# A change to a kernel

A Trainium2 kernel in raw Bass for eight cores. Each change is traced through the code before it is run; then its result is given, and at the end why.

## The inputs

From the reference program:

~~~python
D_MODEL = 1024
BATCH = 2
SEQ = 8192
DEPTH = 1
GRID_W = 64
HEAD_DIM = 64
A_Q_HEADS = 8
A_KV_HEADS = 2
A_GROUP = A_Q_HEADS // A_KV_HEADS
A_WIDTH = A_Q_HEADS * HEAD_DIM
B_HEADS = 4
B_V_DIM = 2 * HEAD_DIM
B_WIDTH = B_HEADS * B_V_DIM
ROPE_THETA = 10000.0
AXIAL_THETA = 10000.0
Q_BLOCK = 128
NORM_EPS = 1e-6
D_FF = -(-8 * D_MODEL // (3 * 256)) * 256
SPLIT_SIZES = (
    A_Q_HEADS * HEAD_DIM,
    A_KV_HEADS * HEAD_DIM,
    A_KV_HEADS * HEAD_DIM,
    B_HEADS * 2 * HEAD_DIM,
    B_HEADS * 2 * HEAD_DIM,
    B_HEADS * B_V_DIM,
    D_MODEL,
    D_MODEL,
)
IN_WIDTH = sum(SPLIT_SIZES)
def setup_inputs(seed: int = 0) -> dict:
    key = jax.random.key(seed)
    ks = jax.random.split(key, 20)
    def nrm(k, shape, scale):
        return jax.random.normal(k, shape, jnp.float32) * scale
    def gain(k, shape):
        return 1.0 + 0.02 * jax.random.normal(k, shape, jnp.float32)
    return {
        "x": nrm(ks[0], (BATCH, SEQ, D_MODEL), 1.0),
        "norm_mix": gain(ks[1], (DEPTH, D_MODEL)),
        "w_in": nrm(ks[2], (DEPTH, D_MODEL, IN_WIDTH), D_MODEL ** -0.5),
        "q_norm_a": gain(ks[3], (DEPTH, HEAD_DIM)),
        "k_norm_a": gain(ks[4], (DEPTH, HEAD_DIM)),
        "lambda_q1": nrm(ks[5], (DEPTH, HEAD_DIM), 0.1),
        "lambda_k1": nrm(ks[6], (DEPTH, HEAD_DIM), 0.1),
        "lambda_q2": nrm(ks[7], (DEPTH, HEAD_DIM), 0.1),
        "lambda_k2": nrm(ks[8], (DEPTH, HEAD_DIM), 0.1),
        "subln_b": gain(ks[9], (DEPTH, B_V_DIM)),
        "w_proj_a": nrm(ks[10], (DEPTH, A_WIDTH, D_MODEL), A_WIDTH ** -0.5),
        "w_proj_b": nrm(ks[11], (DEPTH, B_WIDTH, D_MODEL), B_WIDTH ** -0.5),
        "w_out": nrm(ks[12], (DEPTH, D_MODEL, D_MODEL), D_MODEL ** -0.5),
        "norm_ffn": gain(ks[13], (DEPTH, D_MODEL)),
        "w_gate_ffn": nrm(ks[14], (DEPTH, D_MODEL, D_FF), D_MODEL ** -0.5),
        "w_up_ffn": nrm(ks[15], (DEPTH, D_MODEL, D_FF), D_MODEL ** -0.5),
        "w_down_ffn": nrm(ks[16], (DEPTH, D_FF, D_MODEL), D_FF ** -0.5),
        "norm_final": gain(ks[17], (D_MODEL,)),
    }
~~~

## The kernel

This version passes the check below. Parts that the changes do not touch are left out, as marked.

~~~python
import math
from collections import namedtuple
from contextlib import ExitStack
import numpy as np
import concourse.bass as bass
import concourse.mybir as mybir
from concourse.bass_utils import run_bass_kernel_spmd
F32 = mybir.dt.float32
BF16 = mybir.dt.bfloat16
AF = mybir.ActivationFunctionType
ALU = mybir.AluOpType
AX = mybir.AxisListType
S = 8192
D = 1024
# ... lines 15 to 18 left out
NVEC = 3 * 1024 + 2 * 64 + 256
# ... lines 20 to 29 left out
def bc_mid(ap2d, h):
    (ps, pn), (s, n) = ap2d.ap
    return bass.AP(ap2d.tensor, ap2d.offset, [[ps, pn], [0, h], [s, n]])
def bc_last(ap2d, n):
    (ps, pn), (s, h) = ap2d.ap
    return bass.AP(ap2d.tensor, ap2d.offset, [[ps, pn], [s, h], [0, n]])
def bc_heads(ap3d, h):
    (ps, pn), (s0, n0), (s1, n1) = ap3d.ap
    return bass.AP(ap3d.tensor, ap3d.offset, [[ps, pn], [s0, n0], [0, h], [s1, n1]])
def heads(ap, h):
    return ap.rearrange("p (h d) -> p h d", h=h)
def wview(w, p=128):
    return w.ap().rearrange("(c p) n -> p c n", p=p)
# ... lines 43 to 45 left out
    def put(self, name, shape, dt):
        n = 4 if dt == F32 else 2
        for k in shape[1:]:
            n *= k
        t = self.nc.alloc_sbuf_tensor_at(name, shape, dt, offset=self.off)
        self.off += (n + 63) // 64 * 64
        assert self.off <= SBUF_END, (name, self.off)
        return t
    def many(self, k, name, shape, dt):
        return [self.put(f"{name}{i}", shape, dt) for i in range(k)]
def Sems(nc, es, prefix, names):
    return namedtuple("Sems", names)(*[es.enter_context(nc.semaphore(prefix + n)) for n in names.split()])
def build_program():
    nc = bass.Bass("TRN2", target_bir_lowering=False)
    def din(name, shape, dt=F32):
        return nc.dram_tensor(name, shape, dt, kind="ExternalInput")
    x_all = din("x_all", [S, D])
    tab_all = din("tab_all", [S, 256])
    w_kva = din("w_kva", [D, 256])
    w_kvb = din("w_kvb", [D, 1024])
    w_q = din("w_q", [D, 1024])
    w_g = din("w_g", [D, 2048])
    w_pa = din("w_pa", [512, D])
    w_pb = din("w_pb", [512, D])
    w_out = din("w_out", [D, D])
    w_gate = din("w_gate", [D, DFF])
    w_up = din("w_up", [D, DFF])
    w_down = din("w_down", [DFF, D])
    vecs = din("vecs", [1, NVEC])
    subln_col = din("subln_col", [128, 1])
    ident_in = din("ident", [128, 128])
    out = nc.dram_tensor("out", [NOWN, D], F32, kind="ExternalOutput")
    kT_scr = nc.dram_tensor("kT_scr", [128, 5 * S], BF16, kind="Internal")
    vA_scr = nc.dram_tensor("vA_scr", [128, 64 * 130], BF16, kind="Internal")
    vB_scr = nc.dram_tensor("vB_scr", [128, 64 * 512], BF16, kind="Internal")
    xT_scr = nc.dram_tensor("xT_scr", [S, D], BF16, kind="Internal")
    g_scr = nc.dram_tensor("g_scr", [NOWN, 2048], BF16, kind="Internal")
    lA_scr = nc.dram_tensor("lA_scr", [16, 4 * 512], F32, kind="Internal")
    lB_scr = nc.dram_tensor("lB_scr", [16, 5 * 512], F32, kind="Internal")
    r_scr = nc.dram_tensor("r_scr", [32, 1024], F32, kind="Internal")
    ss_scr = nc.dram_tensor("ss_scr", [16, 512], F32, kind="Internal")
    rs_scr = nc.dram_tensor("rs_scr", [16, 512], F32, kind="Internal")
    wpa_scr = nc.dram_tensor("wpa_scr", [128, 4 * D], BF16, kind="Internal")
    wpb_scr = nc.dram_tensor("wpb_scr", [128, 4 * D], BF16, kind="Internal")
    wout_scr = nc.dram_tensor("wout_scr", [128, 8 * D], BF16, kind="Internal")
    wgate_scr = [nc.dram_tensor(f"wgate_scr{i}", [128, 8 * WIDTH[i]], BF16, kind="Internal") for i in range(6)]
    wup_scr = [nc.dram_tensor(f"wup_scr{i}", [128, 8 * WIDTH[i]], BF16, kind="Internal") for i in range(6)]
    wdown_scr = nc.dram_tensor("wdown_scr", [128, 22 * D], BF16, kind="Internal")
    x2_scr = nc.dram_tensor("x2_scr", [NOWN, D], F32, kind="Internal")
    with ExitStack() as es:
        es.enter_context(nc.allow_low_precision("bf16 matmul operands, fp32 accumulation"))
        PS = [es.enter_context(nc.psum_tensor(f"ps{i}", [128, 1024], F32)) for i in range(4)]
        m = SbufMap(nc, SBUF_FIRST)
        vec_b = m.put("vec_b", [128, NVEC], F32)
        ident_f = m.put("ident_f", [128, 128], F32)
        ident = m.put("ident_b", [128, 128], BF16)
        ones_f = m.put("ones_f", [128, 128], F32)
        ones_b = m.put("ones_b", [128, 128], BF16)
        eps_t = m.put("eps_t", [128, 1], F32)
# ... lines 105 to 114 stand in the diff
        gk_b = vec_b[:, 3136:3200]
        neglam_col = cst[:, 4:5]
        gcol = cst[:, 5:6]
        eps_col = eps_t[:, 0:1]
        qT_all = U1
        h2T = U1
        oaT = U2[:, 0:4 * NOWN].rearrange("p (h n) -> p h n", h=4)
        obT = U2[:, 4 * NOWN:8 * NOWN].rearrange("p (h n) -> p h n", h=4)
# ... lines 123 to 132 stand in the diff
        def const_dve(dve):
            dve.memset(ones_f[:], 1.0)
            dve.memset(ones_b[:], 1.0)
            dve.memset(eps_t[:], EPS)
            dve.wait_ge(c.idin, 16)
            dve.tensor_copy(ident[:], ident_f[:]).then_inc(c.ident, 1)
        def const_lam_dve(dve):
            dve.wait_ge(c.loaded, 32)
            dve.tensor_tensor(out=lam_w[:, 0:64], in0=vec_b[:, 3200:3264], in1=vec_b[:, 3264:3328], op=ALU.mult)
            dve.tensor_tensor(out=lam_w[:, 64:128], in0=vec_b[:, 3328:3392], in1=vec_b[:, 3392:3456], op=ALU.mult).then_inc(c.dve, 1)
            dve.wait_ge(c.dve, 1)
            dve.tensor_reduce(out=cst[:, 0:2], in_=lam_w[:].rearrange("p (a n) -> p a n", a=2), axis=AX.X, op=ALU.add).then_inc(c.dve, 1)
        def const_lam2_dve(dve):
            dve.wait_ge(c.act, 1)
# ... lines 147 to 149 left out
            dve.tensor_scalar(out=cst[:, 5:6], in0=cst[:, 5:6], scalar1=1.0 - LAMBDA_INIT, scalar2=None, op0=ALU.mult).then_inc(c.dve, 1)
# ... lines 151 to 156 left out
        k_xt = m.many(4, "xt", [128, D], F32)
        k_junk = m.put("xjunk", [128, D], BF16)
        k_xg = m.many(3, "xg", [128, D], BF16)
        k_xT = m.many(4, "xT", [128, 8, 128], BF16)
# ... lines 161 to 166 left out
        k_zA = m.many(2, "zA", [128, 4, 128], F32)
        k_kg = m.put("kg", [128, 4, 128], F32)
        k_u1 = m.put("u1", [128, 512], F32)
        k_u2 = m.put("u2", [128, 512], F32)
        k_sqA = m.put("sqA", [128, 512], F32)
# ... lines 172 to 178 left out
        Wg = m.put("Wg", [128, 8, 2048], BF16)
# ... lines 180 to 182 left out
        k_ln = m.put("xln", [128, 4], F32)
        gx = m.put("gx", [128, 128], F32)
        xTo = [U2[:, i * 1024:(i + 1) * 1024].rearrange("p (c n) -> p c n", c=8) for i in range(4)]
        kstA = [U2[:, 6144 + i * 512:6656 + i * 512] for i in range(2)]
        k_postA = [U2[:, 7168 + i * 512:7680 + i * 512].rearrange("p (t c) -> p t c", t=4) for i in range(2)]
        WkvA = U2[:, 4096:6144].rearrange("p (c n) -> p c n", c=8)
        WkvB = U2[:, 8192:16384].rearrange("p (c n) -> p c n", c=8)
        Wq = U2[:, 16384:24576].rearrange("p (c n) -> p c n", c=8)
        q_Z = PS[0]
        pT_ap = PS[1][:, 0:512].bitcast(BF16)
        k_z = [PS[1][:, 512:768], PS[3][:, 512:768]]
        q_G = [PS[2][:, 0:512], PS[2][:, 512:1024]]
        pQT_ap = PS[3][:, 0:512].bitcast(BF16)
        pKT_ap = PS[3][:, 0:256].bitcast(BF16)
# ... lines 197 to 208 stand in the diff
        def xT_place(t):
            if t % 4 == 0:
                return xTo[t // 4 % 4], kxw[t // 4 % 4], t // 16
            n = t - t // 4 - 1
            return k_xT[n % 4], kxo[n % 4], n // 4
        def GATES(it):
            g, r = it // 4 - LAG, it % 4
# ... lines 216 to 237 stand in the diff
                        pool.wait_ge(c.loaded, 32)
                    pool.wait_ge(k.zA, 4 * (g + 1))
                    if g >= 1:
                        pool.wait_ge(k.u2, g)
                    pool.tensor_tensor(out=heads(k_kg[:].rearrange("p t c -> p (t c)"), 8), in0=heads(k_zA[g % 2][:].rearrange("p t c -> p (t c)"), 8),
                                       in1=bc_mid(gk_b, 8), op=ALU.mult).then_inc(k.kg, 1)
                if it >= 4 * LAG and it % 4 == 0:
                    qg_pool_tabx(pool, it // 4 - LAG)
            for g in range((NT + 4) // 4 - LAG + 1, NQ):
                qg_pool_tabx(pool, g)
        def qg_pool_tabx(pool, g):
            if g == 0:
                pool.wait_ge(k.gx, 1)
            pool.wait_ge(qt[g % 2], 16 * (g // 2 + 1))
            if g >= 2:
                pool.wait_ge(q.tA, g - 1)
            pool.tensor_tensor(out=q_tabx[g % 2][:], in0=q_tab[g % 2][:, 0:128], in1=gx[:], op=ALU.mult).then_inc(q.tabx, 1)
        def kv_load_tab(sp, g):
            if g >= 2:
                sp.wait_ge(k.u2, g - 1)
# ... lines 258 to 263 left out
        def kv_store_xT(sp, t):
            buf, sem, _ = xT_place(t)
            sp.wait_ge(k.xTe, t + 1)
            sp.dma_start(out=xT_scr.ap()[t * 128:(t + 1) * 128, :], in_=buf[:].rearrange("p c n -> p (c n)") if t % 4 else buf.rearrange("p c n -> p (c n)")).then_inc(sem, 16)
        def kv_store_vA(sp, g):
            sp.wait_ge(k.vA, 4 * (g + 1))
            sp.dma_start(out=vA_scr.ap()[:, g * 520:(g + 1) * 520], in_=vstA[g % 2][:].rearrange("p t c -> p (t c)")).then_inc(kvo[g % 2], 16)
        def kv_store_kT(sp, g):
            sp.wait_ge(k.kTe, g + 1)
# ... lines 273 to 276 left out
        def kv_sp(sp):
            for s_ in range(NIT + 5):
                t = s_
                if t < NT:
                    if t >= 4:
                        sp.wait_ge(k.xg, t - 3)
                        sp.wait_ge(k.ssq, t - 3)
                    sp.dma_start(out=k_xt[t % 4][:], in_=x_all.ap()[t * 128:(t + 1) * 128, :]).then_inc(kx[t % 4], 16)
# ... lines 285 to 309 left out
        def at_load0(sp, part):
            if part == 0:
                sp.wait_ge(k.xg, NT)
                sp.wait_ge(k.ssq, NT)
                sp.wait_ge(k.z, NT)
                sp.wait_ge(k.xT, NT)
# ... lines 316 to 320 left out
                sp.wait_ge(kko[1], 16 * (NG // 2 - 1))
                sp.dma_start(out=kTs[0][:, 0:14 * 512], in_=kT_scr.ap()[:, 0:14 * 512]).then_inc(akv[0], 16)
                sp.dma_start(out=Vs[0][:], in_=vA_scr.ap()).then_inc(akv[0], 16)
            else:
                sp.wait_ge(kko[0], 16 * (NG // 2))
                sp.wait_ge(kko[1], 16 * (NG // 2))
                sp.dma_start(out=kTs[0][:, 14 * 512:S], in_=kT_scr.ap()[:, 14 * 512:S]).then_inc(a.klate, 16)
        def kv_pe_T(pe, t):
            pe.wait_ge(k.xg, t + 1)
            if t >= 1:
                pe.wait_ge(k.xTe, t)
            for cc in range(8):
                ins = pe.transpose(pT_ap[:, cc * 128:(cc + 1) * 128], k_xg[t % 3][:, cc * 128:(cc + 1) * 128], ident[:])
            ins.then_inc(k.xT, 1)
        def kv_pe_z(pe, t):
# ... lines 336 to 342 stand in the diff
                ins = pe.matmul(k_z[t % 2], lhsT=xT[:, cc, :], rhs=WkvA[:, cc, :], start=(cc == 0), stop=(cc == 7))
            ins.then_inc(k.z, 1)
        def kv_pe_kT(pe, g):
            pe.wait_ge(k.postA, g + 1)
            if g >= 2:
                pe.wait_ge(q.qTe, g - 1)
            elif g >= 1:
                pe.wait_ge(k.kTe, g)
            for jj in range(4):
                ins = pe.transpose(pKT_ap[:, jj * 128:(jj + 1) * 128], k_postA[g % 2][:, jj, :], ident[:])
            ins.then_inc(k.kT, 1)
# ... lines 354 to 360 stand in the diff
                pe.wait_ge(q.tB, g)
            for cc in range(8):
                pe.matmul(q_Z[:, 0:512], lhsT=xT[:, cc, :], rhs=Wq[:, cc, 0:512], start=(cc == 0), stop=(cc == 7))
                ins = pe.matmul(q_Z[:, 512:1024], lhsT=xT[:, cc, :], rhs=Wq[:, cc, 512:1024], start=(cc == 0), stop=(cc == 7))
            ins.then_inc(q.z, 1)
# ... lines 366 to 372 stand in the diff
                ins = pe.matmul(q_G[n % 2], lhsT=xT[:, cc, :], rhs=Wg[:, cc, (n % 4) * 512:(n % 4 + 1) * 512], start=(cc == 0), stop=(cc == 7))
            ins.then_inc(q.g, 1)
        def qg_pe_qT(pe, g):
            pe.wait_ge(q.postB, g + 1)
            pe.wait_ge(q.postA, g + 1)
            if g + 2 <= NG:
                pe.wait_ge(k.kTe, min(g + 2, NG))
            else:
                pe.wait_ge(q.qTe, g)
            for b in range(8):
                src = q_postA[g % 2] if b < 4 else q_postB[g % 2]
                ins = pe.transpose(pQT_ap[:, b * 128:(b + 1) * 128], src[:, (b % 4) * 128:(b % 4 + 1) * 128], ident[:])
            ins.then_inc(q.qT, 1)
        def kv_pe(pe):
            pe.wait_ge(c.ident, 1)
            kv_pe_T(pe, 0)
            for it in range(NIT):
                G, r = it // 4, it % 4
                g = G - LAG
                if it + 1 < NT:
                    kv_pe_T(pe, it + 1)
                if it < NT:
                    kv_pe_z(pe, it)
# ... lines 396 to 401 left out
                for n in GATES(it):
                    qg_pe_gate(pe, n)
        def kv_act_ssq(act, t):
            act.wait_ge(kx[t % 4], 16 * (t // 4 + 1))
            if t >= 1:
                act.wait_ge(k.ssq, t)
            act.activation(out=k_junk[:], in_=k_xt[t % 4][:], func=AF.Square, accum_out=k_ss[:, t:t + 1]).then_inc(k.ssq, 1)
        def kv_act_rs(act, g):
            four = slice(4 * g, 4 * g + 4)
            act.wait_ge(k.ssq, 4 * g + 4)
            if g >= 1:
                act.wait_ge(k.rsx, g)
            act.activation(out=k_ln[:], in_=k_ss[:, four], func=AF.Ln, scale=1.0 / D, bias=eps_col).then_inc(k.lnx, 1)
            act.wait_ge(k.lnx, g + 1)
            act.activation(out=k_rs[:, four], in_=k_ln[:], func=AF.Exp, scale=-0.5).then_inc(k.rsx, 1)
        def kv_act_hrs(act, g):
            act.wait_ge(k.hsum, g + 1)
            if g >= 1:
                act.wait_ge(k.hrs, g)
            act.activation(out=k_hs[:, 8:16], in_=k_hs[:, 0:8], func=AF.Ln, scale=1.0 / 64, bias=eps_col).then_inc(k.hln, 1)
            act.wait_ge(k.hln, g + 1)
            if g >= 1:
                act.wait_ge(k.postA, g)
            act.activation(out=k_hs[:, 16:24], in_=k_hs[:, 8:16], func=AF.Exp, scale=-0.5).then_inc(k.hrs, 1)
        def qg_act_hrs(act, g):
            act.wait_ge(q.hsum, g + 1)
            if g >= 1:
                act.wait_ge(q.hrs, g)
            act.activation(out=q_hs[:, 8:16], in_=q_hs[:, 0:8], func=AF.Ln, scale=1.0 / 64, bias=eps_col).then_inc(q.hln, 1)
            act.wait_ge(q.hln, g + 1)
            if g >= 1:
                act.wait_ge(q.postA, g)
            act.activation(out=q_hs[:, 16:24], in_=q_hs[:, 8:16], func=AF.Exp, scale=-0.5).then_inc(q.hrs, 1)
# ... lines 435 to 440 left out
        def kv_act(act):
            act.wait_ge(c.ident, 1)
            for t in range(4):
                kv_act_ssq(act, t)
            for it in range(NIT):
                G, r = it // 4, it % 4
# ... lines 447 to 456 left out
                if r == 1:
                    if 0 <= g < NQ:
                        act.wait_ge(q.z, g + 1)
                        if g >= 1:
                            act.wait_ge(q.hsum, g)
                        act.activation(out=q_sq[:], in_=q_Z[:, 0:512], func=AF.Square, scale=k_rs[:, 4 * g:4 * g + 1]).then_inc(q.sq, 1)
                    if 2 <= G < NG + 2:
                        n = G - 2
                        act.wait_ge(k.kT, n + 1)
                        if n >= 2:
                            act.wait_ge(kko[n % 2], 16 * (n // 2))
                        act.activation(out=kstA[n % 2], in_=pKT_ap, func=AF.Copy).then_inc(k.kTe, 1)
                    if 1 <= G < NG + 1:
                        n = G - 1
                        act.wait_ge(k.zA, 4 * (n + 1))
                        if n >= 1:
                            act.wait_ge(k.hsum, n)
                        act.activation(out=k_sqA[:], in_=k_zA[n % 2][:].rearrange("p t c -> p (t c)"), func=AF.Square).then_inc(k.sqA, 1)
# ... lines 475 to 480 stand in the diff
                if it + 4 < NT:
                    kv_act_ssq(act, it + 4)
        def kv_dve_xT(dve, t):
            buf, sem, before = xT_place(t)
            dve.wait_ge(k.xT, t + 1)
            if before:
                dve.wait_ge(sem, 16 * before)
                if t % 4:
                    told = [u for u in range(t) if u % 4 and u - u // 4 - 1 == t - t // 4 - 1 - 4][0]
                    dve.wait_ge(k.z, told + 1)
                else:
                    dve.wait_ge(q.g, 4 * (t // 4 - 4) + 4)
            dve.tensor_copy(buf[:].rearrange("p c n -> p (c n)") if t % 4 else buf.rearrange("p c n -> p (c n)"), pT_ap).then_inc(k.xTe, 1)
        def kv_dve_z(dve, t):
            g, j = t // 4, t % 4
            rs = k_rs[:, t:t + 1]
            zA = k_z[t % 2]
            dve.wait_ge(k.z, t + 1)
            if j == 0:
                dve.wait_ge(k.rsx, g + 1)
                if g >= 2:
                    dve.wait_ge(kvo[g % 2], 16 * (g // 2))
                    dve.wait_ge(k.kg, g - 1)
                    dve.wait_ge(k.sqA, g - 1)
            dve.tensor_scalar(out=k_zA[g % 2][:, j, :], in0=zA[:, 0:128], scalar1=rs, scalar2=None, op0=ALU.mult).then_inc(k.zA, 1)
            dve.tensor_scalar(out=heads(vstA[g % 2][:, j, :], 2)[:, :, 0:64], in0=heads(zA[:, 128:256], 2), scalar1=rs, scalar2=None,
                              op0=ALU.mult).then_inc(k.vA, 1)
        def kv_dve_norm(dve, g):
            tab = k_tab[g % 2]
            dve.wait_ge(k.sqA, g + 1)
            if g >= 1:
                dve.wait_ge(k.hln, g)
            dve.tensor_reduce(out=k_hs[:, 0:8], in_=heads(k_sqA[:], 8), axis=AX.X, op=ALU.add).then_inc(k.hsum, 1)
            dve.wait_ge(k.kg, g + 1)
            dve.wait_ge(kt[g % 2], 16 * (g // 2 + 1))
            if g >= 1:
                dve.wait_ge(k.postA, g)
            for half in range(2):
# ... lines 519 to 522 left out
                dve.tensor_tensor(out=u14, in0=kg4, in1=bc_heads(tab[:, two, 0:64], 2), op=ALU.mult)
                dve.tensor_tensor(out=u24[:, :, :, 0:32], in0=kg4[:, :, :, 32:64], in1=bc_heads(tab[:, two, 64:96], 2), op=ALU.mult)
                ins = dve.tensor_tensor(out=u24[:, :, :, 32:64], in0=kg4[:, :, :, 0:32], in1=bc_heads(tab[:, two, 96:128], 2), op=ALU.mult)
            ins.then_inc(k.u2, 1)
            dve.wait_ge(k.u2, g + 1)
            dve.tensor_tensor(out=k_u1[:], in0=k_u1[:], in1=k_u2[:], op=ALU.add).then_inc(k.usum, 1)
        def kv_dve_post(dve, g):
            dve.wait_ge(k.usum, g + 1)
            dve.wait_ge(k.hrs, g + 1)
            if g >= 2:
                dve.wait_ge(k.kT, g - 1)
            dve.tensor_tensor(out=heads(k_postA[g % 2].rearrange("p t c -> p (t c)"), 8), in0=heads(k_u1[:], 8),
                              in1=bc_last(k_hs[:, 16:24], 64), op=ALU.mult).then_inc(k.postA, 1)
        def qg_dve_rope(dve, z, tab, rs, sem):
            z3, t13, t23 = heads(z, 8), heads(k_t1[:], 8), heads(k_t2[:], 8)
            dve.scalar_tensor_tensor(out=t13, in0=z3, scalar=rs, in1=bc_mid(tab[:, 0:64], 8), op0=ALU.mult, op1=ALU.mult)
            dve.scalar_tensor_tensor(out=t23[:, :, 0:32], in0=z3[:, :, 32:64], scalar=rs, in1=bc_mid(tab[:, 64:96], 8), op0=ALU.mult, op1=ALU.mult)
            dve.scalar_tensor_tensor(out=t23[:, :, 32:64], in0=z3[:, :, 0:32], scalar=rs, in1=bc_mid(tab[:, 96:128], 8),
                                     op0=ALU.mult, op1=ALU.mult).then_inc(sem, 1)
        def qg_dve_B(dve, g):
            dve.wait_ge(q.sq, g + 1)
            if g >= 1:
                dve.wait_ge(q.hln, g)
            dve.tensor_reduce(out=q_hs[:, 0:8], in_=heads(q_sq[:], 8), axis=AX.X, op=ALU.add).then_inc(q.hsum, 1)
            dve.wait_ge(qt[g % 2], 16 * (g // 2 + 1))
            if g >= 1:
                dve.wait_ge(q.usum, g)
# ... lines 550 to 554 left out
        def qg_dve_A(dve, g):
# ... lines 556 to 559 left out
            if g >= 2:
                dve.wait_ge(q.postA, g - 1)
            dve.tensor_tensor(out=q_uq[g % 2][:], in0=k_t1[:], in1=k_t2[:], op=ALU.add).then_inc(q.usum, 1)
        def qg_dve_post(dve, g):
            dve.wait_ge(q.usum, g + 1)
            dve.wait_ge(q.hrs, g + 1)
            if g >= 2:
                dve.wait_ge(q.qT, g - 1)
            dve.tensor_tensor(out=heads(q_postA[g % 2][:], 8), in0=heads(q_uq[g % 2][:], 8), in1=bc_last(q_hs[:, 16:24], 64), op=ALU.mult).then_inc(q.postA, 1)
        def kv_dve(dve):
            dve.memset(vstA[0][:], 1.0)
            dve.memset(vstA[1][:], 1.0).then_inc(k.ones, 1)
            dve.wait_ge(k.ones, 1)
            kv_dve_xT(dve, 0)
            for it in range(NIT):
                G, r = it // 4, it % 4
                g = G - LAG
                if it + 1 < NT:
                    kv_dve_xT(dve, it + 1)
                if it == 5:
                    const_lam_dve(dve)
                    dve.tensor_copy(gx[:, 0:64], gq_b)
                    dve.tensor_copy(gx[:, 64:96], vec_b[:, 3104:3136])
                    dve.tensor_copy(gx[:, 96:128], vec_b[:, 3072:3104]).then_inc(k.gx, 1)
                if it == 12:
                    const_lam2_dve(dve)
                if 0 <= it - 1 < NT:
                    kv_dve_z(dve, it - 1)
# ... lines 588 to 597 left out
        def after_front(e):
            e.wait_ge(q.qTe, NQ)
            e.wait_ge(q.gst, 4 * NQ)
            e.wait_ge(k.kTe, NG)
            e.wait_ge(q.postA, NQ)
# ... lines 603 to 641 left out
        jx = [es.enter_context(nc.semaphore(f"j_xin{i}")) for i in range(3)]
        jvo = [es.enter_context(nc.semaphore(f"j_vout{i}")) for i in range(2)]
        jko = [es.enter_context(nc.semaphore(f"j_kout{i}")) for i in range(2)]
        jb = Sems(nc, es, "j_", "z vB zk post kT kTe")
        akv = [es.enter_context(nc.semaphore(f"a_kv{i}")) for i in range(2)]
        a = Sems(nc, es, "a_", "klate s p half pv lb acc oc oev lev lout l8 sum8 l2 r8 rsc rb oaT L0 l0c ddy dds dsq ss ssc sso c4 cln crs rso rsb obT")
# ... lines 648 to 674 left out
        def job_store_k(sp, gr):
            sp.wait_ge(jb.kTe, 4 * (gr + 1))
            sp.dma_start(out=kT_scr.ap()[:, S:5 * S].rearrange("p (b n) -> p b n", b=4)[:, :, gr * 512:(gr + 1) * 512], in_=j_k[gr % 2]).then_inc(jko[gr % 2], 16)
        def at_sp_sums(sp, ch):
            sp.wait_ge(a.lev, ch + 1)
            if ch < 16:
# ... lines 681 to 684 left out
                sp.dma_start(out=l8[:, 0:4, :], in_=bass.AP(lA_scr, ch * 2048, [[4, 128], [512, 4], [1, 4]])).then_inc(a.l8, 16)
            else:
# ... lines 687 to 692 left out
                sp.dma_start(out=l8[:], in_=bass.AP(lB_scr, n * 2560, [[4, 128], [512, 5], [1, 4]])).then_inc(a.l8, 16)
        def at_sp_recip(sp, ch):
            sp.wait_ge(a.r8, ch + 1)
            sp.dma_start(out=bass.AP(r_scr, ch * 1024, [[4, 128], [512, 2], [1, 4]]), in_=r8[:]).then_inc(a.rsc, 16)
# ... lines 697 to 701 left out
            sp.dma_start(out=r_f[:], in_=bass.AP(r_scr, ch * 1024, [[0, 128], [1, 1024]])).then_inc(a.rb, 16)
        def at_sp_ss(sp, n):
# ... lines 704 to 708 left out
            sp.dma_start(out=c4[:, 0, :], in_=bass.AP(ss_scr, n * 512, [[4, 128], [1, 4]])).then_inc(a.c4, 16)
        def at_sp_rs(sp, n):
            sp.wait_ge(a.crs, n + 1)
            sp.dma_start(out=bass.AP(rs_scr, n * 512, [[4, 128], [1, 4]]), in_=c4[:, 2, :]).then_inc(a.rso, 16)
# ... lines 713 to 715 left out
            sp.dma_start(out=rs_f[:], in_=bass.AP(rs_scr, n * 512, [[0, 128], [1, 512]])).then_inc(a.rsb, 16)
# ... lines 717 to 780 left out
            pe.wait_ge(a.dsq, n + 1)
            pe.wait_ge(a.l0c, n + 1)
            pe.matmul(ss_ap, lhsT=ones_f[:], rhs=sq[:], start=True, stop=True).then_inc(a.ss, 1)
        def job_pe_kT(pe, jn):
            pe.wait_ge(jb.post, 2 * (jn + 1))
            pe.wait_ge(jb.vB, 2 * jn + 1)
            for b in range(4):
                ins = pe.transpose(j_H.bitcast(BF16)[:, b * 128:(b + 1) * 128], j_post[jn % 2][:, b * 128:(b + 1) * 128], ident[:])
            ins.then_inc(jb.kT, 1)
        def job_pe(pe, slot, second):
            jn, i = slot // 4, slot % 4
            if second:
                pass
            elif i == 0:
                pe.wait_ge(jx[jn % 3], 32 * (jn // 3 + 1))
# ... lines 796 to 802 stand in the diff
                pe.wait_ge(jb.kTe, jn + 1)
            c0 = 512 + 256 * i if i < 2 else 256 * (i - 2)
            for cc in range(4 * second, 4 * second + 4):
                ins = pe.matmul(j_H, lhsT=j_xT[jn % 3][:, cc, :], rhs=WkvB[:, cc, c0:c0 + 256], start=(cc == 0), stop=(cc == 7))
            if second:
                ins.then_inc(jb.z, 1)
        def at_pe_half(pe, g, e, start, stop):
            V3 = Vs[slot_of[g // 256]][:, 0:64 * 128].rearrange("p (t c) -> p t c", c=128)
            for mp, r0 in ((0, 64 * e), (1, 64 - 64 * e)):
                ins = pe.matmul(O_ap[:, 512 * mp:512 * mp + 512], lhsT=V3[r0:r0 + 64, g % 64, :], rhs=p_sb[g % NPB][r0:r0 + 64, 512 * mp:512 * mp + 512],
                                start=start, stop=stop)
            return ins
        def at_pe_first(pe, g):
            at_pe_half(pe, g, g % 2, g % 64 == 0, False).then_inc(a.half, 1)
        def at_pe_second(pe, g):
            pe.wait_ge(a.half, g - GB + 1)
            at_pe_half(pe, g, 1 - g % 2, False, g % 64 == 63).then_inc(a.pv, 1)
        def at_pe(pe):
            after_front(pe)
            nxt = 0
            for g in range(NSTEP):
# ... lines 824 to 860 left out
                elif t % 4 == 3:
# ... lines 862 to 898 left out
        def at_dve_oaT(dve, ch):
# ... lines 900 to 902 left out
            dve.tensor_tensor(out=oaT[0:64, u, cols], in0=o_f[0:64, 0:512], in1=r_f[0:64, 0:512], op=ALU.mult)
            dve.tensor_tensor(out=oaT[64:128, u, cols], in0=o_f[0:64, 512:1024], in1=r_f[0:64, 512:1024], op=ALU.mult).then_inc(a.oaT, 1)
# ... lines 905 to 909 left out
        def at_dve_rB(dve, n):
# ... lines 911 to 917 left out
            dve.tensor_scalar(out=r8[:, 1, :], in0=s8[:, 1, :], scalar1=neglam_col, scalar2=None, op0=ALU.mult).then_inc(a.r8, 1)
        def at_dve_dd(dve, n, part):
            if part == 0:
# ... lines 921 to 923 left out
                dve.tensor_tensor(out=dd[:, 0:512], in0=o_f[:, 0:512], in1=r_f[:, 0:512], op=ALU.mult)
            elif part == 1:
                dve.tensor_tensor(out=dd[:, 512:1024], in0=o_f[:, 512:1024], in1=r_f[:, 512:1024], op=ALU.mult).then_inc(a.ddy, 1)
            elif part == 2:
                dve.wait_ge(a.ddy, n + 1)
                dve.tensor_tensor(out=dd[:, 0:512], in0=dd[:, 0:512], in1=dd[:, 512:1024], op=ALU.add).then_inc(a.dds, 1)
            else:
                dve.wait_ge(a.dds, n + 1)
                dve.tensor_tensor(out=sq[:], in0=dd[:, 0:512], in1=dd[:, 0:512], op=ALU.mult).then_inc(a.dsq, 1)
# ... lines 933 to 937 left out
        def at_dve_ob(dve, n):
            h, qc = n // 4, n % 4
            dve.wait_ge(a.rsb, 16 * (n + 1))
            dve.scalar_tensor_tensor(out=obT[:, h, qc * 512:(qc + 1) * 512], in0=dd[:, 0:512], scalar=gcol, in1=rs_f[:],
                                     op0=ALU.mult, op1=ALU.mult).then_inc(a.obT, 1)
# ... lines 943 to 949 left out
        def job_dve_kT(dve, jn):
            gr, jj = jn // 4, jn % 4
            dve.wait_ge(jb.kT, jn + 1)
            if jj == 0 and gr >= 2:
                dve.wait_ge(jko[gr % 2], 16 * (gr // 2))
            dve.tensor_copy(j_k[gr % 2][:, :, jj * 128:(jj + 1) * 128], j_H.bitcast(BF16).rearrange("p (b n) -> p b n", b=4)).then_inc(jb.kTe, 1)
        def job_dve_v(dve, slot):
# ... lines 957 to 963 left out
            dve.tensor_scalar(out=j_v[gr % 2][:, jj, 256 * i:256 * i + 256], in0=j_H, scalar1=k_rs[:, jn:jn + 1], scalar2=None,
                              op0=ALU.mult).then_inc(jb.vB, 1)
        def job_dve_k(dve, slot):
# ... lines 967 to 974 left out
            dve.scalar_tensor_tensor(out=t13, in0=z3, scalar=rs, in1=bc_mid(tab[:, 0:64], 4), op0=ALU.mult, op1=ALU.mult)
            dve.scalar_tensor_tensor(out=t23[:, :, 0:32], in0=z3[:, :, 32:64], scalar=rs, in1=bc_mid(tab[:, 64:96], 4), op0=ALU.mult, op1=ALU.mult)
            dve.scalar_tensor_tensor(out=t23[:, :, 32:64], in0=z3[:, :, 0:32], scalar=rs, in1=bc_mid(tab[:, 96:128], 4),
                                     op0=ALU.mult, op1=ALU.mult).then_inc(jb.zk, 1)
            dve.wait_ge(jb.zk, n + 1)
            if i == 0 and jn >= 2:
                dve.wait_ge(jb.kT, jn - 1)
# ... lines 982 to 1039 left out
        w = Sems(nc, es, "w_", "in_")
        def cast_pool(pool):
            i = 0
            for src, scr, kc, parts in ((w_pa, wpa_scr, 4, 1), (w_pb, wpb_scr, 4, 1), (w_out, wout_scr, 8, 1), (w_down, wdown_scr, 22, 4)):
                for part in range(parts):
                    k0, k1 = part * kc // parts, (part + 1) * kc // parts
                    pool.wait_ge(a.pv, 64 * i + 36)
                    pool.dma_start(out=scr.ap().rearrange("p (c n) -> p c n", c=kc)[:, k0:k1, :], in_=wview(src)[:, k0:k1, :]).then_inc(w.in_, 16)
                    i += 1
            for sc in range(6):
                c0, c1 = sc * 512, sc * 512 + WIDTH[sc]
                for src, scr in ((w_gate, wgate_scr[sc]), (w_up, wup_scr[sc])):
                    pool.wait_ge(a.pv, 64 * i + 36)
                    pool.dma_start(out=scr.ap().rearrange("p (c n) -> p c n", c=8), in_=wview(src)[:, :, c0:c1]).then_inc(w.in_, 16)
# ... lines 1054 to 1073 left out
        mx = [es.enter_context(nc.semaphore(f"m_xin{i}")) for i in range(NP3)]
        mg = [es.enter_context(nc.semaphore(f"m_gin{i}")) for i in range(NP3)]
        mo = [es.enter_context(nc.semaphore(f"m_out{i}")) for i in range(2)]
        fg = [es.enter_context(nc.semaphore(f"f_wg{i}")) for i in range(2)]
        p = Sems(nc, es, "m_", "ya yb ta tb ysum yT ypT xo x2 ssq lnx rsx h2 h2tr h2T")
        f = Sems(nc, es, "f_", "gu e a y x3 o")
# ... lines 1080 to 1135 left out
        def mix_pe_xo(pe, t):
# ... lines 1137 to 1143 left out
            for cc in range(8):
                for hf in range(2):
                    ins = pe.matmul(XO[:, hf * 512:(hf + 1) * 512], lhsT=m_ypT[t % 2][:, cc, :], rhs=Wout[:, cc, hf * 512:(hf + 1) * 512],
                                    start=(cc == 0), stop=(cc == 7))
            ins.then_inc(p.xo, 1)
        def mix_pe_yT(pe, t):
# ... lines 1150 to 1154 left out
            for cc in range(8):
                ins = pe.transpose(pYT_ap[:, cc * 128:(cc + 1) * 128], m_yb[t % 2][:, cc * 128:(cc + 1) * 128], ident[:])
            ins.then_inc(p.yT, 1)
        def mix_pe_hT(pe, t):
# ... lines 1159 to 1163 left out
            for cc in range(8):
                ins = pe.transpose(pHT_ap[:, cc * 128:(cc + 1) * 128], m_h2[t % 2][:, cc * 128:(cc + 1) * 128], ident[:])
# ... lines 1166 to 1191 left out
        def mix_act_norm(act, t):
            st = m_st[t % 2]
            act.wait_ge(p.x2, t + 1)
            if t >= 1:
                act.wait_ge(p.ssq, t)
            if t >= 2:
                act.wait_ge(p.h2, t - 1)
            act.activation(out=m_junk[:], in_=m_x2[t % 2][:], func=AF.Square, accum_out=st[:, 0:1]).then_inc(p.ssq, 1)
            act.wait_ge(p.ssq, t + 1)
            act.activation(out=st[:, 1:2], in_=st[:, 0:1], func=AF.Ln, scale=1.0 / D, bias=eps_col).then_inc(p.lnx, 1)
            act.wait_ge(p.lnx, t + 1)
            act.activation(out=st[:, 2:3], in_=st[:, 1:2], func=AF.Exp, scale=-0.5).then_inc(p.rsx, 1)
# ... lines 1204 to 1220 left out
        def mix_dve_ta(dve, t):
# ... lines 1222 to 1225 left out
            dve.tensor_tensor(out=m_ta[:], in0=PS[0][:], in1=m_gt[t % NP3][:, 0:1024], op=ALU.mult).then_inc(p.ta, 1)
        def mix_dve_tb(dve, t):
            dve.wait_ge(p.yb, t + 1)
            dve.tensor_tensor(out=m_tb[:], in0=PS[1][:], in1=m_gt[t % NP3][:, 1024:2048], op=ALU.mult).then_inc(p.tb, 1)
# ... lines 1230 to 1240 left out
        def mix_dve_h2(dve, t):
            dve.wait_ge(p.rsx, t + 1)
            if t >= 2:
                dve.wait_ge(p.h2tr, t - 1)
            dve.scalar_tensor_tensor(out=m_h2[t % 2][:], in0=m_x2[t % 2][:], scalar=m_st[t % 2][:, 2:3], in1=gffn_b,
                                     op0=ALU.mult, op1=ALU.mult).then_inc(p.h2, 1)
# ... lines 1247 to 1279 left out
        fx = [es.enter_context(nc.semaphore(f"f_xin{i}")) for i in range(2)]
        fo = [es.enter_context(nc.semaphore(f"f_out{i}")) for i in range(2)]
# ... lines 1282 to 1311 left out
        def ff_pe_pair(pe, n):
# ... lines 1313 to 1325 left out
            for cc in range(8):
                pe.matmul(GU[:, 0:512], lhsT=Wgs[i][:, cc, cols], rhs=h2T[:, cc, tk], start=(cc == 0), stop=(cc == 7))
            for cc in range(8):
                ins = pe.matmul(GU[:, 512:1024], lhsT=Wus[i][:, cc, cols], rhs=h2T[:, cc, tk], start=(cc == 0), stop=(cc == 7))
# ... lines 1330 to 1362 left out
        def ff_act_norm(act, t):
            act.wait_ge(f.x3, t + 1)
            if t >= 1:
                act.wait_ge(f.o, t)
                act.wait_ge(p.ssq, NQ + t)
            act.activation(out=f_junk[:], in_=f_x3[:], func=AF.Square, accum_out=f_st[:, 0:1]).then_inc(p.ssq, 1)
            act.wait_ge(p.ssq, NQ + t + 1)
            act.activation(out=f_st[:, 1:2], in_=f_st[:, 0:1], func=AF.Ln, scale=1.0 / D, bias=eps_col).then_inc(p.lnx, 1)
            act.wait_ge(p.lnx, NQ + t + 1)
            act.activation(out=f_st[:, 2:3], in_=f_st[:, 1:2], func=AF.Exp, scale=-0.5).then_inc(p.rsx, 1)
# ... lines 1373 to 1381 left out
        def ff_dve(dve):
            for grp in range(2):
                for j in range(44):
# ... lines 1385 to 1388 left out
                    dve.tensor_tensor(out=aT[:, kk, hf * 512:(hf + 1) * 512], in0=f_e[n % 2][:], in1=PS[n % 2][:, 512:1024], op=ALU.mult).then_inc(f.a, 1)
                for tt in range(8):
# ... lines 1391 to 1397 left out
                    dve.wait_ge(p.rsx, NQ + t + 1)
                    if t >= 2:
                        dve.wait_ge(fo[i], 16 * (t // 2))
                    dve.scalar_tensor_tensor(out=f_o[i][:], in0=f_x3[:], scalar=f_st[:, 2:3], in1=gfin_b, op0=ALU.mult, op1=ALU.mult).then_inc(f.o, 1)
        sp, pool, pe, act, dve = nc.sync, nc.gpsimd, nc.tensor, nc.scalar, nc.vector
# ... lines 1403 to 1425 left out
def _rope_tab(ang):
    c, s = np.cos(ang), np.sin(ang)
    return np.concatenate([c, c], axis=1), np.concatenate([-s, s], axis=1)
def _host_inputs(inputs):
    f = lambda a: np.ascontiguousarray(np.asarray(a, dtype=np.float32))
    x = f(inputs["x"])
    w_in = f(inputs["w_in"])[0]
    w_kva = w_in[:, 512:768]
    w_kvb = np.concatenate([w_in[:, 1792:2304], w_in[:, 1280:1792]], axis=1)
    order = [0, 4, 1, 5, 2, 6, 3, 7]
    aq = np.concatenate([w_in[:, h * 64:(h + 1) * 64] for h in order], axis=1)
    w_q = np.concatenate([aq, w_in[:, 768:1280]], axis=1)
    w_g = w_in[:, 2304:4352]
    vecs = np.concatenate([f(inputs["norm_mix"])[0], f(inputs["norm_ffn"])[0], f(inputs["norm_final"]),
                           f(inputs["q_norm_a"])[0], f(inputs["k_norm_a"])[0],
                           f(inputs["lambda_q1"])[0], f(inputs["lambda_k1"])[0], f(inputs["lambda_q2"])[0], f(inputs["lambda_k2"])[0]])[None, :]
    pos = np.arange(S, dtype=np.float32)
    inv16 = (10000.0 ** (-np.arange(0, 32, 2, dtype=np.float32) / 32)).astype(np.float32)
    inv32 = (10000.0 ** (-np.arange(0, 64, 2, dtype=np.float32) / 64)).astype(np.float32)
    row = np.floor(pos / 64).astype(np.float32)
    col = (pos - row * 64).astype(np.float32)
    angA = np.concatenate([row[:, None] * inv16[None, :], col[:, None] * inv16[None, :]], axis=1).astype(np.float32)
    ang1 = (pos[:, None] * inv32[None, :]).astype(np.float32)
    tcA, tsA = _rope_tab(angA)
    tc1, ts1 = _rope_tab(ang1)
    tab = np.ascontiguousarray(np.concatenate([tcA, tsA, tc1, ts1], axis=1).astype(np.float32))
    common = {
        "w_kva": np.ascontiguousarray(w_kva), "w_kvb": np.ascontiguousarray(w_kvb), "w_q": np.ascontiguousarray(w_q), "w_g": np.ascontiguousarray(w_g),
        "w_pa": np.concatenate([f(inputs["w_proj_a"])[0][h * 64:(h + 1) * 64] for h in order], axis=0), "w_pb": f(inputs["w_proj_b"])[0], "w_out": f(inputs["w_out"])[0],
        "w_gate": f(inputs["w_gate_ffn"])[0], "w_up": f(inputs["w_up_ffn"])[0], "w_down": f(inputs["w_down_ffn"])[0],
        "vecs": np.ascontiguousarray(vecs), "subln_col": np.ascontiguousarray(f(inputs["subln_b"])[0][:, None]),
        "ident": np.eye(128, dtype=np.float32),
    }
    in_maps = []
    for c in range(8):
        b, qb = c // 4, c % 4
        m = dict(common)
        own = np.arange(qb * NOWN, (qb + 1) * NOWN).reshape(NQ, 1, 128)
        other = np.concatenate([np.arange(0, qb * NOWN), np.arange((qb + 1) * NOWN, S)]).reshape(NQ, 3, 128)
        rows = np.concatenate([own, other], axis=1).reshape(S)
        m["x_all"] = x[b][rows]
        m["tab_all"] = tab[rows]
        in_maps.append(m)
    return in_maps
def kernel(**inputs):
    in_maps = _host_inputs(inputs)
    if "nc" not in _NC_CACHE:
# ... lines 1473 to 1475 left out
    outp = np.empty((2, S, D), dtype=np.float32)
# ... lines 1477 to 1480 left out
~~~

## The check

Each version is built for the chip and then run in the instruction-level simulator with its race detector on. The run must end, and the outputs must be finite and agree with the reference within bounds. A version can fail by a data race, a semaphore race, a deadlock, NaN or inf, wrong values, a read of memory that it has not written, or a refusal by the build. The simulator fills memory that was never written with NaN and refuses most reads of bytes that still belong to an earlier tile.

## Change 1, to the kernel above

~~~diff
--- before.py
+++ after.py
@@ -105,10 +105,10 @@
         cst = m.put("cst", [128, 16], F32)
         lam_w = m.put("lam_w", [128, 128], F32)
         k_rs = m.put("xrs", [128, 64], F32)
+        gcol8 = m.put("gcol8", [128, 8], F32)
         U1 = m.put("U1", [128, 8, NOWN], BF16)
         U2 = m.put("U2", [128, 12 * NOWN], BF16)
         stage_off = m.off
-        gmix_b = vec_b[:, 0:1024]
         gffn_b = vec_b[:, 1024:2048]
         gfin_b = vec_b[:, 2048:3072]
         gq_b = vec_b[:, 3072:3136]
@@ -123,10 +123,10 @@
         aT = U2[:, 0:22 * 1024].rearrange("p (k n) -> p k n", k=22)
         pYT_ap = PS[2][:, 0:512].bitcast(BF16)
         pHT_ap = PS[2][:, 512:1024].bitcast(BF16)
-        c = Sems(nc, es, "c_", "idin gmix loaded ident dve act")
+        c = Sems(nc, es, "c_", "idin gcol loaded ident dve act")
         def const_sp(sp):
             sp.dma_start(out=ident_f[:], in_=ident_in.ap()).then_inc(c.idin, 16)
-            sp.dma_start(out=vec_b[:, 0:1024], in_=bass.AP(vecs, 0, [[0, 128], [1, 1024]])).then_inc(c.gmix, 16)
+            sp.dma_start(out=gcol8[:], in_=bass.AP(vecs, 0, [[1, 128], [128, 8]])).then_inc(c.gcol, 16)
         def const_rest_sp(sp):
             sp.dma_start(out=vec_b[:, 1024:NVEC], in_=bass.AP(vecs, 1024, [[0, 128], [1, NVEC - 1024]])).then_inc(c.loaded, 16)
             sp.dma_start(out=cst[:, 5:6], in_=subln_col.ap()).then_inc(c.loaded, 16)
@@ -197,12 +197,13 @@
         kx = [es.enter_context(nc.semaphore(f"k_xin{i}")) for i in range(4)]
         kt = [es.enter_context(nc.semaphore(f"k_tab{i}")) for i in range(2)]
         qt = [es.enter_context(nc.semaphore(f"q_tab{i}")) for i in range(2)]
+        kws = [es.enter_context(nc.semaphore(f"k_win{i}")) for i in range(4)]
         kxo = [es.enter_context(nc.semaphore(f"k_xTout{i}")) for i in range(4)]
         kxw = [es.enter_context(nc.semaphore(f"k_xTown{i}")) for i in range(4)]
         kko = [es.enter_context(nc.semaphore(f"k_kout{i}")) for i in range(2)]
         kvo = [es.enter_context(nc.semaphore(f"k_vout{i}")) for i in range(2)]
         qout = [es.enter_context(nc.semaphore(f"q_gout{i}")) for i in range(4)]
-        k = Sems(nc, es, "k_", "wa wq wg wb ones ssq lnx rsx xg xT xTe z zA vA kg sqA hsum hln hrs u2 usum postA kT kTe gx")
+        k = Sems(nc, es, "k_", "ws ones ssq lnx rsx xg xT xTe z zA vA kg sqA hsum hln hrs u2 usum postA kT kTe gx")
         q = Sems(nc, es, "q_", "z g gst sq hsum hln hrs tabx tB postB tA usum postA qT qTe")
         def own_it(g):
             return 4 * (g + LAG)
@@ -216,22 +217,55 @@
             if not 0 <= g < NQ:
                 return []
             return [4 * g + b for b in ([], [0], [1, 2], [3])[r]]
+        def w_stage(n):
+            if n < 13:
+                return U1[:, 2 * (n % 4):2 * (n % 4) + 2, :].rearrange("p b n -> p (b n)").bitcast(F32)
+            return U1[:, 2 * (n % 4):2 * (n % 4) + 2, 1024:2048].bitcast(F32)
+        def w_load(pool, n):
+            if n >= 4:
+                pool.wait_ge(k.ws, n - 3)
+            if n == 0:
+                pool.dma_start(out=w_stage(0).rearrange("p (c n) -> p c n", c=8), in_=wview(w_kva)).then_inc(kws[0], 16)
+            elif n < 5:
+                pool.dma_start(out=w_stage(n).rearrange("p (c n) -> p c n", c=2), in_=wview(w_q)[:, 2 * n - 2:2 * n, :]).then_inc(kws[n % 4], 16)
+            elif n < 13:
+                pool.dma_start(out=w_stage(n), in_=wview(w_g)[:, n - 5, :]).then_inc(kws[n % 4], 16)
+            else:
+                pool.dma_start(out=w_stage(n), in_=wview(w_kvb)[:, n - 13, :].rearrange("p (b n) -> p b n", b=2)).then_inc(kws[n % 4], 16)
+        def w_scale(pool, n):
+            pool.wait_ge(kws[n % 4], 16 * (n // 4 + 1))
+            if n == 0:
+                pool.wait_ge(c.gcol, 16)
+                for cc in range(8):
+                    ins = pool.tensor_scalar(out=WkvA[:, cc, :], in0=w_stage(0)[:, cc * 256:(cc + 1) * 256], scalar1=gcol8[:, cc:cc + 1], scalar2=None, op0=ALU.mult)
+            elif n < 5:
+                for cc in range(2 * n - 2, 2 * n):
+                    ins = pool.tensor_scalar(out=Wq[:, cc, :], in0=w_stage(n)[:, (cc % 2) * 1024:(cc % 2 + 1) * 1024], scalar1=gcol8[:, cc:cc + 1], scalar2=None, op0=ALU.mult)
+            elif n < 13:
+                ins = pool.tensor_scalar(out=Wg[:, n - 5, :], in0=w_stage(n), scalar1=gcol8[:, n - 5:n - 4], scalar2=None, op0=ALU.mult)
+            else:
+                ins = pool.tensor_scalar(out=WkvB[:, n - 13, :].rearrange("p (b n) -> p b n", b=2), in0=w_stage(n), scalar1=gcol8[:, n - 13:n - 12], scalar2=None, op0=ALU.mult)
+            ins.then_inc(k.ws, 1)
+        def WEIGHTS(it):
+            return {2: [0], 3: [1, 2], 4: [3, 4], 5: [5, 6], 6: [7, 8], 7: [9, 10], 8: [11, 12]}.get(it, [])
         def kv_pool(pool):
-            pool.dma_start(out=WkvA, in_=wview(w_kva)).then_inc(k.wa, 16)
-            pool.wait_ge(c.gmix, 16)
+            for n in range(4):
+                w_load(pool, n)
             for it in range(NT + 6):
                 t = it
                 if t < NT:
                     pool.wait_ge(kx[t % 4], 16 * (t // 4 + 1))
                     if t >= 3:
                         pool.wait_ge(k.xT, t - 2)
-                    pool.tensor_tensor(out=k_xg[t % 3][:], in0=k_xt[t % 4][:], in1=gmix_b, op=ALU.mult).then_inc(k.xg, 1)
-                if it < 4:
-                    pool.dma_start(out=Wq[:, 2 * it:2 * it + 2, :], in_=wview(w_q)[:, 2 * it:2 * it + 2, :]).then_inc(k.wq, 16)
-                if 3 <= it < 7:
-                    pool.dma_start(out=Wg[:, :, (it - 3) * 512:(it - 2) * 512], in_=wview(w_g)[:, :, (it - 3) * 512:(it - 2) * 512]).then_inc(k.wg, 16)
-                if 32 <= it < 48 and it % 2 == 0:
-                    pool.dma_start(out=WkvB[:, it // 2 - 16, :], in_=wview(w_kvb)[:, it // 2 - 16, :]).then_inc(k.wb, 16)
+                    pool.tensor_copy(k_xg[t % 3][:], k_xt[t % 4][:]).then_inc(k.xg, 1)
+                for n in WEIGHTS(it):
+                    w_scale(pool, n)
+                    if n + 4 < 13:
+                        w_load(pool, n + 4)
+                if 12 <= it < 20:
+                    w_load(pool, it + 1)
+                if 16 <= it < 24:
+                    w_scale(pool, it - 3)
                 if 6 <= it < NT + 4 and it % 4 == 2:
                     g = it // 4 - 1
                     if g == 0:
@@ -336,7 +370,7 @@
             xT, _, _ = xT_place(t)
             pe.wait_ge(k.xTe, t + 1)
             if t == 0:
-                pe.wait_ge(k.wa, 16)
+                pe.wait_ge(k.ws, 1)
             if t >= 2:
                 pe.wait_ge(k.vA, t - 1)
             for cc in range(8):
@@ -354,7 +388,7 @@
         def qg_pe_q(pe, g):
             xT, _, _ = xT_place(4 * g)
             if g == 0:
-                pe.wait_ge(k.wq, 64)
+                pe.wait_ge(k.ws, 5)
             else:
                 pe.wait_ge(q.sq, g)
                 pe.wait_ge(q.tA, g)
@@ -366,7 +400,7 @@
         def qg_pe_gate(pe, n):
             xT, _, _ = xT_place(4 * (n // 4))
             if n == 0:
-                pe.wait_ge(k.wg, 64)
+                pe.wait_ge(k.ws, 13)
             if n >= 2:
                 pe.wait_ge(q.gst, n - 1)
             for cc in range(8):
@@ -475,6 +509,10 @@
                 if r == 3:
                     if 0 <= g - 1 < NQ:
                         act.wait_ge(q.qT, g)
+                        if g - 1 == 0:
+                            act.wait_ge(k.ws, 13)
+                        if g - 1 == 8:
+                            act.wait_ge(k.ws, 21)
                         act.activation(out=qT_all[:, :, (g - 1) * 128:g * 128], in_=pQT_ap.rearrange("p (b n) -> p b n", b=8), func=AF.Copy).then_inc(q.qTe, 1)
                 for n in GATES(it):
                     qg_act_gate(act, n)
@@ -796,7 +834,7 @@
                 if jn >= 1:
                     pe.wait_ge(jb.vB, 2 * jn)
                 else:
-                    pe.wait_ge(k.wb, 128)
+                    pe.wait_ge(k.ws, 21)
             elif i <= 2:
                 pe.wait_ge(jb.zk, 2 * jn + i)
             else:
~~~

### Trace

1. Hunks in order.
 - Hunk 1 adds `gcol8` [128, 8] fp32 (32 bytes, padded to 64) and drops `gmix_b`.
 - Hunk 2 renames semaphore `gmix` to `gcol`, and loads the first 1024 entries of `vecs` as `gcol8`.
 - Hunk 3 adds `kws[0..3]` and replaces `wa wq wg wb` by `ws`.
 - Hunk 4 adds `w_stage`, `w_load`, `w_scale` and `WEIGHTS`. Weights are staged as fp32 in `U1`, and Pool scales them into `WkvA`, `Wq`, `Wg`, `WkvB`; `k_xg` becomes a plain copy.
 - Hunks 5 to 7 change PE waits to `k.ws` 1, 5, 13.
 - Hunk 8 adds ACT waits before writes to `qT_all`.
 - Hunk 9 changes the first job's wait to `k.ws` 21.

2. Is `gcol8` right and written before its first read? `[[1, 128], [128, 8]]` puts `vecs[128*cc + p]` at `[p, cc]`. `wview` puts weight row `c*128 + p` at partition p, chunk c, so `gcol8[:, cc:cc + 1]` is the gain of that row. The first reader is `w_scale(0)`, after `pool.wait_ge(c.gcol, 16)`; later scales follow it on the same queue. The last dim of that DMA is strided, which the Trainium skill's DMA page says lowers to one descriptor per element: 1024 small descriptors, slow but far under 65,535 per engine. Moving the gain from x into weight rows leaves the products algebraically unchanged, since the row scale `k_rs` depends on x alone.

3. Do the staging shapes agree? For n < 13, two `U1` rows of 2048 bf16 (2048 follows from `(3, S/…)`: eight `qT_all` blocks over 16 groups of 128) hold 4096 bf16, which is 2048 fp32. `w_kva` needs 8*256 = 2048; `w_q` needs 2*1024; one chunk of `w_g` needs 2048. For n >= 13 the view is [128, 2, 512] fp32, and a `w_kvb` chunk of 1024 is split into (2, 512). Each fits. `tensor_scalar` has SBUF fp32 input, SBUF bf16 output and a [128, 1] fp32 scalar; no PSUM operand reaches Pool.

4. `kws` counts: slot 0 takes n = 0, 4, 8, 12, 16, 20 and slot 1 takes 1, 5, 9, 13, 17. `w_scale(n)` waits `16 * (n // 4 + 1)`: n = 0 waits 16, n = 5 waits 32, n = 13 waits 64. A slot's next load is issued only after `k.ws` shows its earlier scale finished, so one load per `kws` semaphore is in flight. No other load can fill the count.

5. First trips of `kv_pool`. Loads 0 to 3 are issued without waits. At it = 0, 1, 2 the copies wait only for `kx`, and `k_xg` 0 to 2 are written. At it = 2 `w_scale(0)` runs, `k.ws` becomes 1, and `w_load(4)` waits `n - 3` = 1, already on its way. PE meanwhile does T(0), T(1), then `kv_pe_z(0)` at `pe.wait_ge(k.ws, 1)`. Does Pool need anything from PE before it = 2 ends? The xT wait begins at t = 3 with value 1, which T(0) gives. No cycle arises here.

6. Middle trips. At it = 3 scales 1 and 2 run, each followed by loads 5 and 6 (waits 2 and 3). At it = 4, scales 3, 4 and loads 7, 8. At it = 5, scales 5, 6 and loads 9, 10. At it = 6, scales 7, 8 and loads 11, 12. At it = 7, scales 9, 10; at it = 8, scales 11, 12. In this stretch every load n + 4 follows scale n, so its wait `n + 1` is met. At the end of it = 8 thirteen scales have been issued and `k.ws` reaches 13. The value of `LAG` is in left-out lines, but these scales need only xT values up to 6 and `kx`.

7. Now the third batch, where the order in the loop differs:
 `if 12 <= it < 20: w_load(pool, it + 1)`
 `if 16 <= it < 24: w_scale(pool, it - 3)`
 Trip by trip:
 - it = 12: load 13 waits `k.ws` >= 10; met (13).
 - it = 13: load 14 waits 11; met.
 - it = 14: load 15 waits 12; met.
 - it = 15: load 16 waits 13; met exactly.
 - it = 16: load 17 waits `n - 3` = 14.
 Who brings `k.ws` to 14? The fourteenth increment is that of `w_scale(13)`, issued at it = 16 as `it - 3` = 13.

8. Could `w_scale(13)` come before load 17? In the text of the loop body, the load line stands above the scale line in the same trip. `pool.wait_ge(k.ws, n - 3)` is on the Pool queue, and `w_scale` with its `ins.then_inc(k.ws, 1)` is issued later on that same queue. The Trainium skill's PSUM page calls the GpSimdE queue strict FIFO, and the sequencer does not read past an unmet wait, so scale 13 cannot pass it.

9. Could another increment of `k.ws` supply the missing 1? The printed code increments it only in `w_scale`. The visible uses on PE and ACT are waits: 1, 5, 13, 21. Recount of scales before it = 16: `WEIGHTS` gives 1 + 2*6 = 13 entries, n = 0 to 12; nothing between it = 9 and it = 15 scales. So `k.ws` is 13 and the wait for 14 never ends. The wait itself is a true requirement, since load 17 reuses slot 1, held by load 13 that has not been scaled.

10. What follows: Pool stops at it = 16, after `k_xg` for t = 16. PE then starves at `kv_pe_T(17)` on `k.xg` 18, SP at the input loads that wait `k.xg`, and ACT and DVE behind them. The attention stage never begins. This needs no particular timing.

11. Remaining places. ACT's `k.ws` 13 before group 0 covers all full-width stages, and the wait 21 before group 8 covers columns 1024 onward; groups 0 to 7 write columns below 1024, apart from stages 13 to 20. Those ranges do not collide. PE reads of `Wq` (5) and `Wg` (13) match the counts of scales. `WkvB` at `U2[:, 8192:16384]` overlaps no view printed for this phase: `xTo`, `WkvA`, `kstA`, `k_postA` end at 8192 and `Wq` starts at 16384. Growth of 64 bytes against an unseen limit cannot be summed.

12. Weighing: staging, scaling and the `U1` sharing hold up, and no race is found before trip 16. The certain fault is the self-wait on Pool at it = 16: load 17 waits for the increment of scale 13 queued behind it. The forecast is a deadlock on every schedule; a build refusal over some view is only a remote alternative.

Verdict before the run: it deadlocks (chance of passing: 3 in 100).

### Result

The version was refused by the build.

~~~text
ValueError: Your last dimension for vecs ap.ap=[[1, 128], [128, 8]] isn't contiguous! This results in O(n) DMAs for 1 element each. Fix or silence with `dma_start(..., allow_slow_non_contiguous=True)` or `with nc.allow_non_contiguous_dma(reason=...)`, which add [1, 1] padding
  line 1511, in kernel: _NC_CACHE["nc"] = build_program()
  line 1441, in build_program: kv_sp(sp)
  line 320, in kv_sp: const_sp(sp)
  line 129, in const_sp: sp.dma_start(out=gcol8[:], in_=bass.AP(vecs, 0, [[1, 128], [128, 8]])).then_inc(c.gcol, 16)
~~~

## Trying a fix

The message rejects the source pattern `[[1, 128], [128, 8]]` that hunk 2 gave to `const_sp`: its last dimension steps 128 elements, so all 1024 gains are single-element transfers. Step 2 saw the stride but judged it only slow. A repair can supply the same [p, cc] values with a unit last step. A host array made as `subln_col` is does that, without the silencing flag. Steps 7 to 9 name a second fault behind it: at it = 16 `w_load(17)` waits for `k.ws` 14, while thirteen scales have been issued and `w_scale(13)` stands behind that wait on Pool. Its repair puts the scale line before the load line; the wait itself protects slot 1 and must stay.

~~~diff
--- before.py
+++ after.py
@@ -74,4 +74,5 @@
     vecs = din("vecs", [1, NVEC])
     subln_col = din("subln_col", [128, 1])
+    gmix_col = din("gmix_col", [128, 8])
     ident_in = din("ident", [128, 128])
     out = nc.dram_tensor("out", [NOWN, D], F32, kind="ExternalOutput")
@@ -127,5 +128,5 @@
         def const_sp(sp):
             sp.dma_start(out=ident_f[:], in_=ident_in.ap()).then_inc(c.idin, 16)
-            sp.dma_start(out=gcol8[:], in_=bass.AP(vecs, 0, [[1, 128], [128, 8]])).then_inc(c.gcol, 16)
+            sp.dma_start(out=gcol8[:], in_=gmix_col.ap()).then_inc(c.gcol, 16)
         def const_rest_sp(sp):
             sp.dma_start(out=vec_b[:, 1024:NVEC], in_=bass.AP(vecs, 1024, [[0, 128], [1, NVEC - 1024]])).then_inc(c.loaded, 16)
@@ -263,8 +264,8 @@
                     if n + 4 < 13:
                         w_load(pool, n + 4)
+                if 16 <= it < 24:
+                    w_scale(pool, it - 3)
                 if 12 <= it < 20:
                     w_load(pool, it + 1)
-                if 16 <= it < 24:
-                    w_scale(pool, it - 3)
                 if 6 <= it < NT + 4 and it % 4 == 2:
                     g = it // 4 - 1
@@ -1493,4 +1494,5 @@
         "w_gate": f(inputs["w_gate_ffn"])[0], "w_up": f(inputs["w_up_ffn"])[0], "w_down": f(inputs["w_down_ffn"])[0],
         "vecs": np.ascontiguousarray(vecs), "subln_col": np.ascontiguousarray(f(inputs["subln_b"])[0][:, None]),
+        "gmix_col": np.ascontiguousarray(f(inputs["norm_mix"])[0].reshape(8, 128).T),
         "ident": np.eye(128, dtype=np.float32),
     }
~~~

Element [p, cc] of `gmix_col` is gain 128*cc + p, as before, and its rows are contiguous. With the swap, scale 13 precedes load 17, and scales 14 to 16 precede loads 18 to 20, so every wait can be met and `k.ws` ends at 21. The build had already passed the SBUF allocations. The remaining risks are that the left-out launch code may not forward a new input, and that the Pool scales or the three-dimensional bitcast, which the refusal hid, may fail. Chance of passing: 80 in 100.

The patched version passed the check.

The run confirms that the build accepts the `gmix_col` load, that the input reaches the kernel, and that the whole program ends with right values; the patched version was not run on a chip. The patch cures the fault and keeps the change. The swap was never run alone, so the deadlock is established by the count, not by a run. The swap gives up nothing: load 17 may be issued only once scale 13 has finished, and loads 18 to 20 depend on scales 14 to 16 in the same way.

## Why change 1 failed

The rule comes from the message: in raw Bass, as here, `dma_start` raises on a source whose last dimension is strided unless an allowance is given, and the only one entered in the printed part, `nc.allow_low_precision`, is a different one. Before the change the pattern `[[0, 128], [1, 1024]]` ended in step 1. The second fault's rule: on one in-order queue, a wait cannot be met by an increment queued behind it.

On a chip. The build refuses this version, so no program exists and nothing reaches a chip.

The trace in hindsight. Step 2 went wrong. It noticed that "the last dim of that DMA is strided" and closed with "slow but far under 65,535 per engine". It took the descriptor limit as the only constraint on the call and assumed that the builder accepts such a pattern. Step 12 then left a refusal "over some view" as a remote alternative. That the builder raises here is stated by the message, not by the printed code.

Step 3's derivation of 2048, "(3, S/…)", is not a derivation. The two reshapes in `_host_inputs` give it: `own` holds NOWN = 128 * NQ rows and `other` holds S - NOWN = 3 * 128 * NQ rows, so NOWN is S / 4 = 2048.

Steps 7 to 9 hold on recount.

Step 6 ends on a false sentence, that the scales up to it = 8 "need only xT values up to 6 and `kx`". Each scale also waits for its `kws`, and at it = 6 Pool waits for `c.loaded` 32 and `k.zA` 4 before it reaches the scales of it = 7 and 8. The count of thirteen scales issued before it = 16 comes from `WEIGHTS` and stands.

To carry over. When a change adds a `dma_start`, read the last dimension of its DRAM access pattern, whether the pattern is built by hand or comes from a view: if it steps over more than one element with a step greater than 1, and no allowance for that stands on the call or around it, expect this builder to refuse it before any run-time fault in the same change can be met.
